# HGRN2 mixer rework: event order within a head, decay exponentials moved to PSUM, 64-wide score blocks, and a new interleave of the Vector engine's steps

A Trainium2 kernel in raw Bass, reviewed for correctness before it was run.

## The reference

~~~python
import jax, jax.numpy as jnp
from jax import lax
import numpy as np
D_MODEL = 1024
BATCH = 1
SEQ = 512
DEPTH = 1
HGRN_HEADS = 4
HGRN_HEAD_DIM = 128
HGRN_WIDTH = HGRN_HEADS * HGRN_HEAD_DIM
HGRN_CHUNK = 64
FOX_HEADS = 8
FOX_HEAD_DIM = 64
FOX_WIDTH = FOX_HEADS * FOX_HEAD_DIM
FOX_QBLOCK = 128
PEER_HEADS = 8
PEER_DK = 256
PEER_DK_HALF = PEER_DK // 2
N_KEYS = 128
N_EXPERTS = N_KEYS * N_KEYS
PEER_TOPK = 16
PEER_CHUNK = 128
RMS_EPS = 1e-6
_IN_SIZES = (HGRN_WIDTH, HGRN_WIDTH, HGRN_WIDTH, HGRN_WIDTH,
             FOX_WIDTH, FOX_WIDTH, FOX_WIDTH, FOX_HEADS,
             D_MODEL, D_MODEL)
IN_WIDTH = sum(_IN_SIZES)
IN_SPLITS = tuple(int(v) for v in np.cumsum(_IN_SIZES)[:-1])
kernel_name = "hgrn2_fox_gated_peer_block"
def rms_norm(x, w):
    xf = x.astype(jnp.float32)
    y = xf * lax.rsqrt(jnp.mean(xf * xf, axis=-1, keepdims=True) + RMS_EPS)
    return (y * w.astype(jnp.float32)).astype(x.dtype)
def hgrn2_mixer(q, f_logit, i, g, lb, norm_w):
    B, S, _ = q.shape
    C, H, dh = HGRN_CHUNK, HGRN_HEADS, HGRN_HEAD_DIM
    n_chunks = S // C
    f32 = jnp.float32
    qf = jax.nn.silu(q.astype(f32))
    f = lb + (1.0 - lb) * jax.nn.sigmoid(f_logit.astype(f32))
    log_f = jnp.log(f)
    k = 1.0 - f
    def to_chunks(t):
        return t.reshape(B, n_chunks, C, H, dh).transpose(1, 0, 3, 2, 4)
    qc, kc, vc, lfc = to_chunks(qf), to_chunks(k), to_chunks(i.astype(f32)), to_chunks(log_f)
    causal = jnp.tril(jnp.ones((C, C), dtype=bool))
    def step(state, inp):
        qb, kb, vb, lfb = inp
        cum = jnp.cumsum(lfb, axis=-2)
        diff = cum[..., :, None, :] - cum[..., None, :, :]
        decay = jnp.exp(jnp.where(causal[:, :, None], diff, -jnp.inf))
        scores = jnp.einsum('bhtk,bhsk,bhtsk->bhts', qb, kb, decay)
        o = jnp.einsum('bhts,bhsv->bhtv', scores, vb) \
            + jnp.einsum('bhtk,bhkv->bhtv', qb * jnp.exp(cum), state)
        last = cum[..., -1:, :]
        new_state = jnp.exp(last[..., 0, :])[..., None] * state \
            + jnp.einsum('bhsk,bhsv->bhkv', kb * jnp.exp(last - cum), vb)
        return new_state, o
    s0 = jnp.zeros((B, H, dh, dh), f32)
    _, o = lax.scan(step, s0, (qc, kc, vc, lfc))
    o = o.transpose(1, 0, 3, 2, 4).reshape(B, S, H, dh)
    o = o * lax.rsqrt(jnp.mean(o * o, axis=-1, keepdims=True) + RMS_EPS)
    o = o * norm_w.astype(f32).reshape(H, dh)
    o = o.reshape(B, S, HGRN_WIDTH) * jax.nn.silu(g.astype(f32))
    return o.astype(q.dtype)
def fox_attention(q, k, v, f_logit, f_bias):
    B, S, _ = q.shape
    H, dh, QB = FOX_HEADS, FOX_HEAD_DIM, FOX_QBLOCK
    nb = S // QB
    log_f = jax.nn.log_sigmoid(f_logit.astype(jnp.float32) + f_bias.astype(jnp.float32))
    c = jnp.cumsum(log_f, axis=1).transpose(0, 2, 1)
    scale = dh ** -0.5
    qh = q.reshape(B, S, H, dh).transpose(0, 2, 1, 3) * scale
    kh = k.reshape(B, S, H, dh).transpose(0, 2, 1, 3)
    vh = v.reshape(B, S, H, dh).transpose(0, 2, 1, 3)
    q_blocks = qh.reshape(B, H, nb, QB, dh).transpose(2, 0, 1, 3, 4)
    cq_blocks = c.reshape(B, H, nb, QB).transpose(2, 0, 1, 3)
    key_pos = jnp.arange(S)
    def block(args):
        qb, cqb, bi = args
        s = jnp.einsum('bhqd,bhkd->bhqk', qb, kh).astype(jnp.float32)
        s = s + cqb[..., :, None] - c[..., None, :]
        q_pos = bi * QB + jnp.arange(QB)
        mask = key_pos[None, :] <= q_pos[:, None]
        p = jax.nn.softmax(jnp.where(mask, s, -jnp.inf), axis=-1)
        return jnp.einsum('bhqk,bhkd->bhqd', p.astype(vh.dtype), vh)
    o = lax.map(block, (q_blocks, cq_blocks, jnp.arange(nb)))
    return o.transpose(1, 0, 3, 2, 4).reshape(B, S, FOX_WIDTH)
def peer_ffn(x, w_q, sub_keys, u_table, v_table):
    B, S, D = x.shape
    T = B * S
    xt = x.reshape(T, D)
    q = (xt @ w_q).reshape(T, PEER_HEADS, 2, PEER_DK_HALF)
    s = jnp.einsum('thpd,hpnd->thpn', q, sub_keys).astype(jnp.float32)
    s1, i1 = lax.top_k(s[:, :, 0], PEER_TOPK)
    s2, i2 = lax.top_k(s[:, :, 1], PEER_TOPK)
    cand = (s1[..., :, None] + s2[..., None, :]).reshape(T, PEER_HEADS, PEER_TOPK * PEER_TOPK)
    cand_idx = (i1[..., :, None] * N_KEYS + i2[..., None, :]).reshape(T, PEER_HEADS, PEER_TOPK * PEER_TOPK)
    top_s, pos = lax.top_k(cand, PEER_TOPK)
    idx = jnp.take_along_axis(cand_idx, pos, axis=-1)
    gates = jax.nn.softmax(top_s, axis=-1).astype(x.dtype)
    nc = T // PEER_CHUNK
    HK = PEER_HEADS * PEER_TOPK
    def chunk(args):
        xc, ic, gc = args
        u = u_table[ic]
        a = jax.nn.gelu(jnp.einsum('cd,ced->ce', xc, u), approximate=False) * gc
        return jnp.einsum('ce,ced->cd', a, v_table[ic])
    out = lax.map(chunk, (xt.reshape(nc, PEER_CHUNK, D),
                          idx.reshape(nc, PEER_CHUNK, HK),
                          gates.reshape(nc, PEER_CHUNK, HK)))
    return out.reshape(B, S, D)
def setup_inputs(seed: int = 0) -> dict:
    key = jax.random.key(seed)
    ks = jax.random.split(key, 16)
    f32 = jnp.float32
    nrm = lambda k, shape, s: jax.random.normal(k, shape, f32) * s
    return {
        "x": nrm(ks[0], (BATCH, SEQ, D_MODEL), 1.0),
        "norm_mix_w": 1.0 + nrm(ks[1], (DEPTH, D_MODEL), 0.02),
        "w_in": nrm(ks[2], (DEPTH, D_MODEL, IN_WIDTH), D_MODEL ** -0.5),
        "hgrn_lb_logits": nrm(ks[3], (DEPTH + 1, HGRN_WIDTH), 0.5),
        "hgrn_norm_w": 1.0 + nrm(ks[4], (DEPTH, HGRN_WIDTH), 0.02),
        "fox_f_bias": 2.0 + nrm(ks[5], (DEPTH, FOX_HEADS), 0.5),
        "w_branch_hgrn": nrm(ks[6], (DEPTH, HGRN_WIDTH, D_MODEL), HGRN_WIDTH ** -0.5),
        "w_branch_fox": nrm(ks[7], (DEPTH, FOX_WIDTH, D_MODEL), FOX_WIDTH ** -0.5),
        "w_out": nrm(ks[8], (DEPTH, D_MODEL, D_MODEL), D_MODEL ** -0.5),
        "norm_ffn_w": 1.0 + nrm(ks[9], (DEPTH, D_MODEL), 0.02),
        "peer_w_q": nrm(ks[10], (DEPTH, D_MODEL, PEER_HEADS * PEER_DK), D_MODEL ** -0.5),
        "peer_sub_keys": nrm(ks[11], (DEPTH, PEER_HEADS, 2, N_KEYS, PEER_DK_HALF), PEER_DK_HALF ** -0.5),
        "peer_u": nrm(ks[12], (DEPTH, N_EXPERTS, D_MODEL), D_MODEL ** -0.5),
        "peer_v": nrm(ks[13], (DEPTH, N_EXPERTS, D_MODEL), 0.5),
        "norm_final_w": 1.0 + nrm(ks[14], (D_MODEL,), 0.02),
    }
def reference(x, norm_mix_w, w_in, hgrn_lb_logits, hgrn_norm_w, fox_f_bias, w_branch_hgrn,
              w_branch_fox, w_out, norm_ffn_w, peer_w_q, peer_sub_keys, peer_u, peer_v,
              norm_final_w):
    lb_all = jnp.cumsum(jax.nn.softmax(hgrn_lb_logits.astype(jnp.float32), axis=0), axis=0)
    h = x
    for l in range(DEPTH):
        xn = rms_norm(h, norm_mix_w[l])
        proj = xn @ w_in[l]
        hq, hf, hi, hg, fq, fk, fv, ff, ga, gb = jnp.split(proj, IN_SPLITS, axis=-1)
        a = hgrn2_mixer(hq, hf, hi, hg, lb_all[l], hgrn_norm_w[l])
        b = fox_attention(fq, fk, fv, ff, fox_f_bias[l])
        merged = jax.nn.sigmoid(ga) * (a @ w_branch_hgrn[l]) \
            + jax.nn.sigmoid(gb) * (b @ w_branch_fox[l])
        h = h + merged @ w_out[l]
        h = h + peer_ffn(rms_norm(h, norm_ffn_w[l]), peer_w_q[l], peer_sub_keys[l],
                         peer_u[l], peer_v[l])
    return rms_norm(h, norm_final_w)
_drawn_inputs = setup_inputs
def setup_inputs(seed=0):
    import zlib
    import numpy as np
    out = dict(_drawn_inputs(seed))
    spreads = {}
    factors = {'hgrn_norm_w': 3.012, 'norm_final_w': 2.874}
    for name, (base, spread) in spreads.items():
        noise = np.random.default_rng([zlib.crc32(name.encode()), seed]).standard_normal(out[name].shape)
        drawn = base * np.exp(spread * noise) if base else spread * noise
        out[name] = __import__('jax').numpy.asarray(drawn.astype(out[name].dtype))
    for name, factor in factors.items():
        out[name] = (out[name] * factor).astype(out[name].dtype)
    return out
~~~

## The kernel before

This version passed the check below.

Parts that the change does not touch are left out, as marked.

~~~python
import concourse.bass as bass
from concourse import mybir
from contextlib import ExitStack
F32 = mybir.dt.float32
F32R = mybir.dt.float32r
BF16 = mybir.dt.bfloat16
U32 = mybir.dt.uint32
ALU = mybir.AluOpType
ACT = mybir.ActivationFunctionType
AX = mybir.AxisListType
P = 128
D = 1024
T = 512
KD = D // P
NT = T // P
HH, HF = 4, 8
DHF = 64
FR = 64 + HF
PH = 8
NK = 128
NC = NK
TOPK = 16
EPS = 1e-6
W = KD * P
LOWEST = -3.0e38
RAW, SPL, RING = 4, 8, 4
LEAD = 4
EARLY = 2
LOAD_LEAD = 7
COL_HF = [512 + P * i for i in range(4)]
COL_HQ = [P * i for i in range(4)]
COL_HI = [1024 + P * i for i in range(4)]
COL_FV = [3072 + P * i for i in range(4)]
COL_FF = [None]
COL_FQ = [2048 + P * i for i in range(4)]
COL_FK = [2560 + P * i for i in range(4)]
COL_GATES = [3592 + P * i for i in range(16)]
COL_HG = [1536 + P * i for i in range(4)]
COLS = COL_HF + COL_HQ + COL_HI + COL_FV + COL_FF + COL_FQ + COL_FK + COL_GATES[:12] + COL_HG + COL_GATES[12:]
N_IN = len(COLS)
HF0, HQ0, HI0, FV0, FF0, FQ0, FK0, GA0, HG0 = 0, 4, 8, 12, 16, 17, 21, 25, 37
BR0 = N_IN
WO0 = BR0 + KD
WQ0 = WO0 + KD
NQ = PH * 2
U0 = WQ0 + NQ
V0 = U0 + NC
N_UNITS = V0 + NC
LEVELS = 7
EV_DIAG, EV_OFFX, EV_OFFY, EV_OUT, EV = 7, 8, 9, 10, 11
HG_STEP0 = 10
FX_STEP0 = 32
ON_STEP = [HG_STEP0 + (EV * (h + 1) - 1) // 2 for h in range(HH)]
ROOT_STEP = 34
ROW_STEP = [35, 36, 38, 39]
FIRST = 6
PAIRS_FX = HF // 2
SCORES_STEP = [FX_STEP0] + [FX_STEP0 + 3 * p - 1 for p in range(1, PAIRS_FX)]
BLOCKS = [(0, 3), (0, 2), (0, 0), (1, 3), (1, 2), (1, 0), (0, 1), (1, 1)]
BLOCK_MAX = [1, 3, 3, 4, 6, 6, 7, 8]
P_AT = {3: 0, 2: 512, 0: 896, 1: 1024}
PT_AT = {0: 0, 1: 512, 3: 896, 2: 1024}
TB = 32
QUAD = 4
TS = 3
DT = T - P
S0 = TS * P
TILES = [3, 0, 1, 2]
SLOTS = PH * TOPK
ROWS = 6
NQUAD = DT // QUAD
HOTS = 4
PAIRS = 3
AWS = 3
LAST = 2
WARM = 6
def exp_events(e):
    return (e // EV) * 8 + min(e % EV, 7) + (1 if e % EV > EV_OFFX else 0)
def gate_no(n):
    if GA0 <= n < HG0:
        return n - GA0
    return n - GA0 - 4 if HG0 + 4 <= n < N_IN else None
def hgrn_slots(n):
    lo = 2 * (n - HG_STEP0)
    return [e for e in (lo, lo + 1) if 0 <= e < EV * HH]
def exp_slot(e):
    return ((e // EV) * LEVELS + e % EV) % 3
def spl_slot(n):
    return n % SPL if n < U0 else n % RING
def spl_before(n):
    return max([m for m in range(max(0, n - SPL), n) if spl_slot(m) == spl_slot(n)], default=None)
def build(nc, xT, w_in, w_ff, c_head, norm_mix, lb_logits, hgrn_norm, fox_bias, w_a, w_b, w_out, norm_ffn, w_q, keys,
          u_t, u_rows, v_tab, norm_final, c_f32, c_mask, c_iota, y):
    gates_d = nc.dram_tensor("gates_raw", (16, P, T), F32, kind="Internal").ap()
    scores_d = nc.dram_tensor("key_scores", (NT, P, NQ, NK), F32, kind="Internal").ap()
    gelu_d = nc.dram_tensor("gelu_ux", (NC, P, DT), F32, kind="Internal").ap()
    dense_d = nc.dram_tensor("dense_gates", (DT // TB, P, NC * TB), F32, kind="Internal").ap()
    outer = ExitStack()
    def sb(ctx, name, shape, dt=F32):
        return ctx.enter_context(nc.sbuf_tensor(name, shape, dt))
    def sem(name):
        return outer.enter_context(nc.semaphore(name))
    with outer:
        raw = sb(outer, "raw", [P, RAW, W])
        spl_a = sb(outer, "spl_a", [P, 2, RING, W], F32R)
        act = sb(outer, "act", [P, 2, KD, T], F32R)
        ab = sb(outer, "ab", [P, KD, T])
        cst = sb(outer, "cst", [P, 3, P])
        nrm = sb(outer, "nrm", [P, 16, KD])
        ident, ones = cst[:, 0, :], cst[:, 2, :]
        bank = [outer.enter_context(nc.psum_tensor(f"bank{i}", [P, T], F32)) for i in range(6)]
        x_rows = outer.enter_context(nc.psum_tensor("x_rows", [P, 2, T], F32))
# ... lines 113 to 157 left out
        def split_hi(eng, n):
            s = n % RAW
            eng.wait_ge(unit_loaded[s], 16 * loads_before(n, s))
            if spl_before(n) is not None:
                eng.wait_ge(unit_used, last_step(spl_before(n)) + 1)
            eng.activation(spl(n, 0, slice(0, W)), raw[:, s, :], ACT.Copy).then_inc(hi_done, 1)
        def split_lo(eng, n):
            eng.wait_ge(hi_done, n + 1)
            eng.tensor_tensor(spl(n, 1, slice(0, W)), raw[:, n % RAW, :],
                              spl(n, 0, slice(0, W)).bitcast(F32), ALU.subtract).then_inc(lo_done, 1)
        def passes(out, w_hi, w_lo, x_hi, x_lo, first, last):
            nc.tensor.matmul(out, w_hi, x_hi, start=first, stop=False)
            nc.tensor.matmul(out, w_hi, x_lo, start=False, stop=False)
            return nc.tensor.matmul(out, w_lo, x_hi, start=False, stop=last)
        def unit_product(out, n, src, chunks=None, cols=slice(0, T)):
            for k in range(KD):
                if chunks:
# ... lines 175 to 180 left out
        with ctx:
# ... lines 182 to 233 left out
            def pbank(n):
                return bank[n] if n < FIRST else bank[n % 2]
            def level_view(buf, h_size):
                return buf.rearrange("p (b u x) -> p b u x", u=2, x=h_size)
            def sync_mixers(sp):
# ... lines 239 to 265 left out
            def gpsimd_mixers(pool):
                pool.memset(stat[:, :, :], 1.0).then_inc(pool_zero, 1)
                pool.memset(s_diag[:, :, :], 0.0).then_inc(pool_zero, 1)
                pool.wait_ge(consts_in, 16)
                pool.tensor_copy(masked[:, :, :], cst[:, 0:2, :]).then_inc(pool_zero, 1)
# ... lines 271 to 283 left out
                for n in range(N_IN):
# ... lines 285 to 295 left out
                    if n == FF0 + 5:
# ... lines 297 to 303 left out
                        link(pool.tensor_copy(negc3[64:FR, :], negc[64:FR, :]))
                        pool.nop(nofuse=True).then_inc(c_ready, 1)
            def fox_scores(a, i):
                if i == 3:
# ... lines 308 to 319 left out
            def fox_probs_t(a, j):
                if a == 1 and j == 2:
                    return lev[:, 2, 0:256]
                return [probs_t, probs_tb][a][:, PT_AT[j]:PT_AT[j] + (NT - j) * P]
            def act_fox_exp(act_e, p):
                if p:
                    act_e.wait_ge(fx_tr, 5 * p)
                for b, (a, i) in enumerate(BLOCKS):
                    act_e.wait_ge(fx_max, 8 * p + BLOCK_MAX[b])
                    act_e.activation(fox_probs(a, i), fox_scores(a, i), ACT.Exp, bias=stat[:, 0, b:b + 1],
                                     accum_out=stat[:, 1, b:b + 1]).then_inc(fx_exp, 1)
            def act_fox_trout(act_e, p):
                if p:
                    act_e.wait_ge(fx_pv, p)
                for a in range(2):
                    for x in range(2):
                        act_e.wait_ge(fx_tr, 5 * p + 2 * a + x + 1)
                        act_e.activation([probs_t, probs_tb][a][:, x * T:(x + 1) * T],
                                         bank[[4 + x, 2 + x][a]][:, :], ACT.Copy).then_inc(fx_trout, 1)
                act_e.wait_ge(fx_tr, 5 * p + 5)
                for a in range(2):
                    act_e.activation(fox_probs_t(a, 2), fox_tr_bank(a, 2), ACT.Copy).then_inc(fx_trout, 1)
            def hgrn_exp(act_e, e):
                if e >= EV * HH:
                    return
                h, l = divmod(e, EV)
                if l < LEVELS:
                    b = exp_slot(e)
                    act_e.wait_ge(hg_diff, h * LEVELS + l + 1)
                    act_e.activation(lev[:, b, :], lev[:, b, :], ACT.Exp).then_inc(hg_exp, 1)
                elif l == EV_OFFX:
                    if h == 0:
                        act_e.wait_ge(f_scan, HH)
                    if h >= 1:
                        act_e.wait_ge(hg_mm, EV * (h - 1) + EV_OFFY + 1)
                    c = cum[:, h, :].rearrange("p (i x) -> p i x", i=NT)
                    act_e.activation(off_q[:, 0:2, :], c[:, 1:3, :], ACT.Exp)
                    act_e.activation(off_q[:, 3, :], c[:, 3, :], ACT.Exp)
                    for i, slot in ((0, 3), (1, 1), (2, 2)):
                        act_e.activation(off_k[:, slot, :], c[:, i, :], ACT.Exp,
                                         bias=c[:, i, P - 1:P], scale=-1.0)
                    act_e.activation(etot[:, 0:2], c[:, 1:3, P - 1], ACT.Exp).then_inc(hg_exp, 1)
            def unit_of_step(n):
                if n < HG_STEP0:
                    return n + LEAD + 2
                return n + LEAD if n >= HG_STEP0 + 2 else None
            def scalar_mixers(act_e):
                act_e.wait_ge(pool_zero, 1)
# ... lines 368 to 385 left out
                act_e.wait_ge(mean_ready, 1)
                act_e.activation(lev[:, 1, :], lev[:, 0, :], ACT.Sqrt).then_inc(root_ready, 1)
                act_e.wait_ge(lb_diff, 1)
                act_e.activation(lbt[:, 2:4, :], lbt[:, 2:4, :], ACT.Exp).then_inc(lb_exp, 1)
                for n in range(N_IN):
                    if n >= EARLY and unit_of_step(n) is not None:
# ... lines 392 to 395 left out
                    if n < HQ0:
                        act_e.wait_ge(proj_out[n % 2], n // 2 + 1)
                        act_e.activation(kk[:, n, :], kk[:, n, :], ACT.Sigmoid).then_inc(f_sig, 1)
                    elif n < HI0:
                        act_e.wait_ge(proj_out[n % 2], n // 2 + 1)
                        if n - HQ0 >= 2:
                            act_e.wait_ge(q_done, n - HQ0 - 1)
                        act_e.activation(lev[:, n % 2, :], ab[:, n - HQ0, :], ACT.Sigmoid).then_inc(sig_ready, 1)
                    elif n < FF0:
                        i = n % 4
# ... lines 406 to 411 left out
                    elif HG0 <= n < HG0 + 4:
                        h = n - HG0
                        act_e.wait_ge(proj_out[n % 2], n // 2 + 1)
                        if h >= 2:
                            act_e.wait_ge(g_done, h - 1)
                        act_e.activation(lev[:, n % 2, :], kk[:, h, :], ACT.Sigmoid).then_inc(sig_ready, 1)
                    if n == HI0 - 1:
                        for h in range(HH):
                            act_e.wait_ge(f_ready, h + 1)
                            act_e.activation(cum[:, h, :], cum[:, h, :], ACT.Ln).then_inc(logf_ready, 1)
                    if n == HG_STEP0 - 1:
                        hgrn_exp(act_e, 0)
# ... lines 424 to 426 left out
                    if n == FF0 + 2:
                        act_e.wait_ge(ff_abs, 1)
                        act_e.activation(ff[:, 1, :], ff[:, 1, :], ACT.Exp).then_inc(achain, 1)
                        act_e.wait_ge(achain, 1)
                        act_e.activation(ff[:, 1, :], ff[:, 1, :], ACT.Ln, bias=1.0).then_inc(ff_soft, 1)
                    if n in SCORES_STEP:
                        act_fox_exp(act_e, SCORES_STEP.index(n))
                    if n - 1 in ON_STEP:
                        h = ON_STEP.index(n - 1)
                        act_e.wait_ge(hg_post, EV * (h + 1))
                        act_e.activation(kk[:, h, :], ab[:, h, :], ACT.Square).then_inc(on_sq, 1)
                    if n == ROOT_STEP:
                        for h in range(HH):
                            act_e.wait_ge(on_mean, h + 1)
                            act_e.activation(cum[:, h, :], cum[:, h, :], ACT.Sqrt).then_inc(on_root, 1)
            def vector_mixers(dve):
                steps = [0]
# ... lines 444 to 460 left out
                dve.wait_ge(small_in, 16 * 4)
                link(dve.tensor_tensor(lbt[:, 4, :], lbt[:, 0, :], lbt[:, 1, :], ALU.max))
                link(dve.tensor_tensor(lbt[:, 2, :], lbt[:, 0, :], lbt[:, 4, :], ALU.subtract))
                dve.tensor_tensor(lbt[:, 3, :], lbt[:, 1, :], lbt[:, 4, :], ALU.subtract).then_inc(lb_diff, 1)
                dve.wait_ge(mean_mm, 1)
                dve.tensor_scalar(lev[:, 0, :], bank[6][:, :], 1.0 / D, EPS, ALU.mult, ALU.add) \
                    .then_inc(mean_ready, 1)
                dve.wait_ge(root_ready, 1)
                dve.reciprocal(rs[:, :], lev[:, 1, :]).then_inc(rs_ready, 1)
                dve.wait_ge(rs_ready, 1)
                dve.wait_ge(lb_exp, 1)
                link(dve.tensor_tensor(lbt[:, 5, :], lbt[:, 2, :], lbt[:, 3, :], ALU.add))
                link(dve.reciprocal(lbt[:, 6, :], lbt[:, 5, :]))
                link(dve.tensor_tensor(lbt[:, 4, :], lbt[:, 2, :], lbt[:, 6, :], ALU.mult))
                link(dve.tensor_scalar(lbt[:, 5, :], lbt[:, 4, :], -1.0, 1.0, ALU.mult, ALU.add))
                link(dve.tensor_scalar(lbt[:, 6, :], lbt[:, 5, :], -1.0, None, ALU.mult))
                def pre1(e):
                    if e >= EV * HH or e % EV >= LEVELS:
                        return
                    h, l = divmod(e, EV)
                    hs = 64 >> l
                    c = level_view(cum[:, h, :], hs)
                    o = level_view(lev[:, exp_slot(e), :], hs)
                    mid = c[:, :, 0, hs - 1:hs].to_broadcast([P, T // (2 * hs), hs])
                    dve.tensor_tensor(o[:, :, 1, :], c[:, :, 1, :], mid, ALU.subtract)
                    dve.tensor_tensor(o[:, :, 0, :], mid, c[:, :, 0, :], ALU.subtract).then_inc(hg_diff, 1)
                def pre2(e):
                    if e >= EV * HH:
                        return
                    h, l = divmod(e, EV)
                    if l < LEVELS:
                        hs = 64 >> l
                        o = level_view(lev[:, exp_slot(e), :], hs)
                        q = level_view(ab[:, h, :], hs)
                        k = level_view(kk[:, h, :], hs)
                        dve.wait_ge(hg_exp, exp_events(e) + 1)
                        dve.tensor_tensor(o[:, :, 1, :], o[:, :, 1, :], q[:, :, 1, :], ALU.mult)
                        dve.tensor_tensor(o[:, :, 0, :], o[:, :, 0, :], k[:, :, 0, :], ALU.mult) \
                            .then_inc(hg_pre, 1)
                    elif l == EV_OFFX:
                        q = ab[:, h, :].rearrange("p (i x) -> p i x", i=NT)
                        k = kk[:, h, :].rearrange("p (i x) -> p i x", i=NT)
                        dve.wait_ge(hg_exp, exp_events(e) + 1)
                        dve.tensor_tensor(off_q[:, 0:2, :], off_q[:, 0:2, :], q[:, 1:3, :], ALU.mult)
                        dve.tensor_tensor(off_q[:, 3, :], off_q[:, 3, :], q[:, 3, :], ALU.mult)
                        dve.tensor_tensor(off_k[:, 1:3, :], off_k[:, 1:3, :], k[:, 1:3, :], ALU.mult)
                        link(dve.tensor_tensor(off_k[:, 3, :], off_k[:, 3, :], k[:, 0, :], ALU.mult))
                        dve.tensor_scalar(off_q[:, 2, :], off_q[:, 3, :], etot[:, 1:2], None, ALU.mult)
                        dve.tensor_scalar(off_k[:, 0, :], off_k[:, 3, :], etot[:, 0:1], None, ALU.mult) \
                            .then_inc(hg_pre, 1)
                def post(e):
                    h, l = divmod(e, EV)
                    b = bank[2 + e % 2]
                    dve.wait_ge(hg_mm, e + 1)
                    if l <= EV_DIAG:
                        if e >= 1:
                            dve.wait_ge(hg_post, e)
                        ins = dve.copy_predicated(s_diag[:, :, :],
                                                  masks[:, l:l + 1, :].to_broadcast([P, NT, P]),
                                                  b[:, :].rearrange("p (i x) -> p i x", i=NT))
                    elif l == EV_OFFX:
                        ins = dve.tensor_copy(s_off[:, 0:4, :], b[:, :].rearrange("p (i x) -> p i x", i=NT))
                    elif l == EV_OFFY:
                        ins = dve.tensor_copy(s_off[:, 4:6, :],
                                              b[:, 0:2 * P].rearrange("p (i x) -> p i x", i=2))
                    else:
                        ins = dve.tensor_copy(ab[:, h, :], b[:, :])
                    ins.then_inc(hg_post, 1)
                def fox_norm(p):
                    dve.wait_ge(fx_score, p + 1)
                    for b, (a, i) in enumerate(BLOCKS):
                        dve.tensor_reduce(stat[:, 0, b:b + 1], fox_scores(a, i), AX.X, ALU.max, negate=True) \
                            .then_inc(fx_max, 1)
                    fox_scale(p, 0)
                    if p == 0:
                        fox_scale(p, 1)
                def fox_scale(p, half):
                    of = slice(4 * half, 4 * half + 4)
                    dve.wait_ge(fx_exp, 8 * p + 4 * half + 4)
                    link(dve.reciprocal(stat[:, 2, of], stat[:, 1, of]))
                    for b in range(4 * half, 4 * half + 4):
                        x = fox_probs(*BLOCKS[b])
                        dve.tensor_scalar(x, x, stat[:, 2, b:b + 1], None, ALU.mult).then_inc(fx_norm, 1)
                def fox_out(p):
                    dve.wait_ge(fx_pv, p + 1)
                    dve.tensor_copy(ab[:, 4 + p, :], bank[7][:, :]).then_inc(fx_out, 1)
                for n in range(N_IN):
                    pr = pbank(n)
                    if n - 3 in ON_STEP:
                        h = ON_STEP.index(n - 3)
                        dve.wait_ge(on_mm, h + 1)
                        dve.tensor_scalar(cum[:, h, :], bank[4 + h][:, :], 1.0 / P, EPS,
                                          ALU.mult, ALU.add).then_inc(on_mean, 1)
                    for e in hgrn_slots(n):
                        pre2(e + 1)
                        pre1(e + 2)
                        post(e)
                    if n - 1 in SCORES_STEP[1:]:
                        fox_scale(SCORES_STEP.index(n - 1), 1)
                    if n == N_IN - 1:
                        for k in range(KD):
                            dve.wait_ge(ab_hi, k + 1)
                            dve.tensor_tensor(abs_[:, 1, k, :], ab[:, k, :], abs_[:, 0, k, :].bitcast(F32),
                                              ALU.subtract).then_inc(ab_lo, 1)
                    if not HI0 <= n < FF0:
                        dve.wait_ge(unit_used, n + 1)
                    if n < HQ0:
                        dve.tensor_tensor(kk[:, n, :], pr[:, :], rs[:, :], ALU.mult).then_inc(proj_out[n % 2], 1)
                    elif n < HI0:
                        dve.tensor_tensor(ab[:, n - HQ0, :], pr[:, :], rs[:, :], ALU.mult) \
                            .then_inc(proj_out[n % 2], 1)
                    elif n == FF0:
                        dve.tensor_tensor(ff[:, 0, :], pr[0:FR, :], rs[0:FR, :], ALU.mult) \
                            .then_inc(proj_out[n % 2], 1)
                    elif FQ0 <= n < FK0:
                        dve.scalar_tensor_tensor(out=ab[:, 4 + n - FQ0, :], in0=pr[:, :], scalar=DHF ** -0.5,
                                                 in1=rs[:, :], op0=ALU.mult, op1=ALU.mult) \
                            .then_inc(proj_out[n % 2], 1)
                    elif FK0 <= n < GA0:
                        dve.tensor_tensor(fk[:, n - FK0, :], pr[:, :], rs[:, :], ALU.mult) \
                            .then_inc(proj_out[n % 2], 1)
                    elif gate_no(n) is not None:
                        g = gate_no(n)
                        if g >= 2:
# ... lines 585 to 606 left out
                    if n == HI0 - 1:
                        dve.wait_ge(pool_zero, 4)
                        dve.wait_ge(consts_in, 16)
                        for h in range(HH):
# ... lines 611 to 614 left out
                            ins.then_inc(f_scan, 1)
                        dve.wait_ge(f_scan, HH)
                    if n == FF0 + 5:
                        dve.wait_ge(ff_log, 1)
                        dve.tensor_tensor_scan(negc[:, :], ff[:, 1, :], ff[:, 0, :], 0.0,
                                               ALU.mult, ALU.subtract).then_inc(ff_scan, 1)
                    if n == HG_STEP0 - 1:
                        dve.wait_ge(q_done, HH)
                        pre1(0)
                        pre1(1)
# ... lines 625 to 637 left out
                    if HG0 < n <= HG0 + 4:
                        h = n - 1 - HG0
                        dve.wait_ge(sig_ready, 4 + h + 1)
                        link(dve.tensor_tensor(lev[:, (n - 1) % 2, :], kk[:, h, :], lev[:, (n - 1) % 2, :], ALU.mult))
                        dve.tensor_tensor(ab[:, h, :], ab[:, h, :], lev[:, (n - 1) % 2, :], ALU.mult) \
                            .then_inc(g_done, 1)
            def tensor_mixers(pe):
                def project(n):
# ... lines 646 to 648 left out
                    out = pbank(n)[:, :]
                    if HI0 <= n < FF0:
                        i, s0 = n % 4, (n & ~3) % SPL
                        t = slice(i * P, (i + 1) * P)
                        half = spl_a if s0 < RING else spl_b
                        for k in range(KD):
                            c = slice(k * P, (k + 1) * P)
                            ins = passes(out, act[:, 0, k, t], act[:, 1, k, t], half[:, 0, :, c],
                                         half[:, 1, :, c], k == 0, k == KD - 1)
                    else:
                        ins = unit_product(out, n, act, (pe, xw_lo) if n == 0 else None)
                    ins.then_inc(unit_used, 1)
                def hgrn_mm(e):
                    h, l = divmod(e, EV)
                    b = bank[2 + e % 2]
                    if e >= 2:
                        pe.wait_ge(hg_post, e - 1)
                    hs = slice(h * P, (h + 1) * P)
                    if l < LEVELS:
                        pe.wait_ge(hg_pre, exp_events(e) + 1)
                        f = lev[:, exp_slot(e), :]
                        for i in range(NT):
                            c = slice(i * P, (i + 1) * P)
                            ins = nc.tensor.matmul(b[:, c], f[:, c], f[:, c], start=True, stop=True)
                    elif l == EV_DIAG:
                        for i in range(NT):
                            c = slice(i * P, (i + 1) * P)
                            ins = nc.tensor.matmul(b[:, c], kk[:, h, c], ab[:, h, c], start=True, stop=True)
                    elif l == EV_OFFX:
                        pe.wait_ge(hg_pre, exp_events(e) + 1)
                        for cols, s, q in ((slice(0, P), 3, slice(0, 1)), (slice(P, 3 * P), 0, slice(1, 3)),
                                           (slice(3 * P, T), 2, slice(3, 4))):
                            ins = nc.tensor.matmul(b[:, cols], off_k[:, s, :], off_q[:, q, :],
                                                   start=True, stop=True)
                    elif l == EV_OFFY:
                        ins = nc.tensor.matmul(b[:, 0:2 * P], off_k[:, 1, :], off_q[:, 1:3, :],
                                               start=True, stop=True)
                    else:
                        pe.wait_ge(hg_post, e)
                        nc.tensor.matmul(b[:, 0:P], hv[:, 0, hs], s_diag[:, 0, :], start=True, stop=False)
                        nc.tensor.matmul(b[:, P:T], hv[:, 0, hs], s_off[:, 0:3, :], start=False, stop=False)
                        nc.tensor.matmul(b[:, P:2 * P], hv[:, 1, hs], s_diag[:, 1, :], start=False, stop=False)
                        nc.tensor.matmul(b[:, 2 * P:T], hv[:, 1, hs], s_off[:, 4:6, :], start=False, stop=False)
                        nc.tensor.matmul(b[:, 2 * P:3 * P], hv[:, 2, hs], s_diag[:, 2, :],
                                         start=False, stop=False)
                        nc.tensor.matmul(b[:, 3 * P:T], hv[:, 2, hs], s_off[:, 3, :], start=False, stop=False)
                        ins = nc.tensor.matmul(b[:, 3 * P:T], hv[:, 3, hs], s_diag[:, 3, :],
                                               start=False, stop=True)
                    ins.then_inc(hg_mm, 1)
                def fox_scores_mm(p):
                    if p == 0:
                        pe.wait_ge(c_ready, 2)
                        pe.wait_ge(on_mean, HH - 1)
                        pe.wait_ge(hg_post, EV * HH)
                    else:
                        pe.wait_ge(fx_trout, 6 * p)
                    for a in range(2):
                        for i in (3, 2, 0, 1):
                            if p and (a, i) == (1, 1):
                                pe.wait_ge(fx_out, p)
                            o = fox_scores(a, i)
                            nc.tensor.matmul(o, head_row[:, 2 * p + a, :], negc3[:, 0:(i + 1) * P],
                                             start=i != 0, stop=False)
                            nc.tensor.matmul(o[:, i * P:(i + 1) * P], masked[:, 0, :], masked[:, 1, :],
                                             start=False, stop=False)
                    for i in (3, 2, 0, 1):
                        for a in range(2):
                            rows = slice(DHF * a, DHF * (a + 1))
                            ext = (i + 1) * P
                            ins = nc.tensor.matmul(fox_scores(a, i), ab[rows, 4 + p, i * P:ext],
                                                   fk[rows, p, 0:ext], start=False, stop=i != 2)
                    ins.then_inc(fx_score, 1)
                def fox_transposes(p):
# ... lines 722 to 729 left out
                def fox_pv(p):
                    pe.wait_ge(fx_trout, 6 * (p + 1))
                    if p == 0:
                        pe.wait_ge(on_mean, HH)
                    for j in range(NT):
                        for a in range(2):
# ... lines 736 to 743 left out
                for n in range(N_IN):
                    project(n)
                    if n == 2:
                        pe.wait_ge(consts_in, 16)
                        pe.wait_ge(sum_ready, KD - 1)
                        nc.tensor.matmul(bank[6][:, :], ones, kc[:, 0, :], start=True, stop=True).then_inc(mean_mm, 1)
                    if n == FIRST - 1:
                        pe.wait_ge(rs_ready, 1)
                        for i in range(NT):
                            c = slice(i * P, (i + 1) * P)
                            ins = nc.tensor.transpose(bank[7][:, c], rs[:, c], ident)
                        ins.then_inc(rs_tr, 1)
                    for e in hgrn_slots(n):
                        hgrn_mm(e)
                    p, part = divmod(n - FX_STEP0, 3)
                    if part == 1 and 0 <= p < PAIRS_FX:
                        fox_transposes(p)
                    if part == 2 and 0 <= p < PAIRS_FX:
                        fox_pv(p)
                    if n in SCORES_STEP:
                        fox_scores_mm(SCORES_STEP.index(n))
                    if n - 2 in ON_STEP:
                        h = ON_STEP.index(n - 2)
                        pe.wait_ge(on_sq, h + 1)
                        nc.tensor.matmul(bank[4 + h][:, :], ones, kk[:, h, :], start=True, stop=True) \
                            .then_inc(on_mm, 1)
        ctx = ExitStack()
        with ctx:
            abs_ = sb(ctx, "ab_split", [P, 2, KD, T], F32R)
            gate = sb(ctx, "gate", [P, 2, 2, T])
            part = sb(ctx, "part", [P, 2, T])
            mbuf = sb(ctx, "mbuf", [P, 2, T])
            xbuf = sb(ctx, "xbuf", [P, 2, T])
            sqb = sb(ctx, "sqb", [P, 2, T])
            nb = sb(ctx, "nb", [P, 2, T])
            scs = sb(ctx, "scs", [P, 2, NT, NK])
            key_t = sb(ctx, "key_t", [P, NQ, NK])
            qt = sb(ctx, "qt", [P, 2, T])
# ... lines 782 to 830 left out
            def scalar_queries(act_e):
                for k in range(KD):
                    act_e.wait_ge(g_done, k + 1 if k < HH else HH)
                    if k >= HH:
                        act_e.wait_ge(fx_out, k - HH + 1)
                    act_e.activation(abs_[:, 0, k, :], ab[:, k, :], ACT.Copy).then_inc(ab_hi, 1)
                for n in range(BR0, U0):
                    split_hi(act_e, n + LEAD)
# ... lines 839 to 845 left out
                    elif n < WQ0:
                        c = n - WO0
                        act_e.wait_ge(h_ready, c + 1)
                        if c >= 2:
                            act_e.wait_ge(h_ms, c - 1)
                        act_e.activation(sqb[:, c % 2, :], ab[:, c, :], ACT.Square).then_inc(h_sq, 1)
                        act_e.wait_ge(hw_ready, c + 1)
                        act_e.activation(abs_[:, 0, c, :], mbuf[:, c % 2, :], ACT.Copy).then_inc(hw_hi, 1)
# ... lines 854 to 861 left out
            def vector_queries(dve):
# ... lines 863 to 888 left out
                dve.wait_ge(h_ms, KD)
                dve.tensor_scalar(nb[:, 0, :], bank[6][:, :], 1.0 / D, EPS, ALU.mult, ALU.add).then_inc(h_mean, 1)
                dve.wait_ge(h_root, 1)
                dve.reciprocal(nb[:, 0, :], nb[:, 1, :]).then_inc(mchain, 1)
# ... lines 893 to 919 left out
            def tensor_queries(pe):
# ... lines 921 to 963 left out
                for j in range(NQ):
                    n = WQ0 + j
                    pe.wait_ge(lo_done, n + 1)
                    if j >= 2:
                        pe.wait_ge(qt_ready, j - 1)
                    unit_product(bank[j % 2][:, :], n, abs_, (pe, hw_lo) if j == 0 else None).then_inc(unit_used, 1)
                    if j == 0:
                        mean_square(KD - 2)
# ... lines 972 to 1044 left out
        with ctx:
# ... lines 1046 to 1083 left out
            GATES_MIX_AT, GELU_MIX_AT = [119, 122], [120, 123]
            FINAL_W_AT = 110
            SCORES_AT = [0, 0, 0, 8, 14, 19, 24, 30, 35, 41, 46, 52, 58, 64, 70, 76]
            EXP_AT = [22, 45, 67, 89]
            SLOTS_AT = [None, 47, 70, 89]
            GATHER_AT = [6, 6, 6, 7, 8, 8, 10, 11, 13, 14, 15, 16, 17, 18, 20, 21, 22, 23, 24, 25, 26, 27, 28, 28,
# ... lines 1090 to 1095 left out
            PAIR_DOTS = [0, 2, 4, 4, 6, 6, 6, 6, 6, 4, 4, 4, 4, 4, 4, 4]
            PAIR_QUADS = [0, 0, 0, 0, 0, 0, 0, 0, 0, 8, 8, 8, 8, 8, 8, 8]
            PIECES = 8
# ... lines 1099 to 1110 left out
            ROW_STEPS = 122
            block = ctx.enter_context(nc.Block())
            @block.sync
            def _(sp):
# ... lines 1115 to 1126 left out
                for j in range(2 * NC):
# ... lines 1128 to 1140 left out
                    if j == FINAL_W_AT:
                        sp.wait_ge(tk_slots, NT)
                        sp.dma_start(lists[:, :], norm_final).then_inc(final_in, 16)
                    part_no = (j - NC) // 4 + 2
# ... lines 1145 to 1150 left out
                for i in range(TS):
                    for half in range(2):
# ... lines 1153 to 1156 left out
                        sp.dma_start(y[i * P:(i + 1) * P, half * T:(half + 1) * T],
                                     rows[:, i, half * T:(half + 1) * T]).then_inc(stored, 16)
                sp.wait_ge(stored, 16 * (2 * TS + 1))
            @block.gpsimd
# ... lines 1161 to 1243 left out
            def _(dve):
                count = [0]
                made = [0, 0]
                def mark(ins):
                    count[0] += 1
                    ins.then_inc(tchain, 1)
                def settle(hold=False):
                    dve.wait_ge(tchain, count[0])
                    if hold:
# ... lines 1253 to 1379 left out
                def add_row(g):
# ... lines 1381 to 1387 left out
                    elif s == 1:
                        dve.tensor_scalar(acc[:, 1, :], row, a_row[:, 1:2], None, ALU.mult).then_inc(row_used, 1)
                    else:
                        dve.wait_ge(row_used, g - 1)
# ... lines 1392 to 1460 left out
            def _(pe):
# ... lines 1462 to 1479 left out
                for j in range(NC):
                    n = U0 + j
                    pe.wait_ge(lo_done, n + 1)
                    if j >= 2:
                        pe.wait_ge(z_free, j - 1)
                    unit_product(bank[j % 2][:, 0:DT], n, act, cols=slice(0, DT)).then_inc(unit_used, 1)
                    for q in range(NQUAD):
                        if quad_chunk(q) != j:
# ... lines 1488 to 1505 left out
                pe.wait_ge(row_used, SLOTS)
                residual([x_rows[:, 0, :], x_rows[:, 1, :]], TS, True).then_inc(row_h, 1)
                for j in range(NC - LAST):
                    expert_ready_for(j)
# ... lines 1510 to 1520 left out
def kernel(x, norm_mix_w, w_in, hgrn_lb_logits, hgrn_norm_w, fox_f_bias, w_branch_hgrn, w_branch_fox,
# ... lines 1522 to 1567 left out
    args = {n: nc.dram_tensor("in_" + n, a.shape, mybir.dt.from_np(a.dtype), kind="ExternalInput").ap()
            for n, a in arrays.items()}
    y = nc.dram_tensor("out_y", (T, D), F32, kind="ExternalOutput").ap()
# ... lines 1571 to 1574 left out
~~~

## The change

The change shortens the HGRN2 part of the mixer phase. Each head now runs its cross-block events first, then the seven decay levels, the diagonal and the output. The output event can therefore issue its cross-block products before waiting for the last diagonal update. Decay differences and their exponentials live in PSUM banks 5 to 7, closer to the Scalar engine, and the product with q and k goes to the SBUF ring `lev`. Score matmuls compute only the 64-wide blocks that the masks keep, and the Vector engine prepares the next events before it evacuates the current ones.

~~~diff
--- before.py
+++ after.py
@@ -46,9 +46,10 @@
 U0 = WQ0 + NQ
 V0 = U0 + NC
 N_UNITS = V0 + NC
 LEVELS = 7
-EV_DIAG, EV_OFFX, EV_OFFY, EV_OUT, EV = 7, 8, 9, 10, 11
+HGRN_HALF = 64
+EV_OFFX, EV_OFFY, EV_LEVEL, EV_DIAG, EV_OUT, EV = 0, 1, 2, 9, 10, 11
 HG_STEP0 = 10
 FX_STEP0 = 32
 ON_STEP = [HG_STEP0 + (EV * (h + 1) - 1) // 2 for h in range(HH)]
 ROOT_STEP = 34
@@ -74,18 +75,21 @@
 AWS = 3
 LAST = 2
 WARM = 6
 def exp_events(e):
-    return (e // EV) * 8 + min(e % EV, 7) + (1 if e % EV > EV_OFFX else 0)
+    return (e // EV) * (LEVELS + 1) + min(e % EV, 1) + min(max(e % EV - EV_LEVEL, 0), LEVELS)
+def level_of(e):
+    l = e % EV - EV_LEVEL
+    return l if e < EV * HH and 0 <= l < LEVELS else None
 def gate_no(n):
     if GA0 <= n < HG0:
         return n - GA0
     return n - GA0 - 4 if HG0 + 4 <= n < N_IN else None
 def hgrn_slots(n):
     lo = 2 * (n - HG_STEP0)
     return [e for e in (lo, lo + 1) if 0 <= e < EV * HH]
 def exp_slot(e):
-    return ((e // EV) * LEVELS + e % EV) % 3
+    return ((e // EV) * LEVELS + level_of(e)) % 3
 def spl_slot(n):
     return n % SPL if n < U0 else n % RING
 def spl_before(n):
     return max([m for m in range(max(0, n - SPL), n) if spl_slot(m) == spl_slot(n)], default=None)
@@ -338,17 +342,21 @@
                                          bank[[4 + x, 2 + x][a]][:, :], ACT.Copy).then_inc(fx_trout, 1)
                 act_e.wait_ge(fx_tr, 5 * p + 5)
                 for a in range(2):
                     act_e.activation(fox_probs_t(a, 2), fox_tr_bank(a, 2), ACT.Copy).then_inc(fx_trout, 1)
+            def mean_bank(h):
+                return bank[4 if h < HH - 1 else 7][:, :]
+            def decay_bank(e):
+                return bank[5 + exp_slot(e)][:, :]
             def hgrn_exp(act_e, e):
                 if e >= EV * HH:
                     return
-                h, l = divmod(e, EV)
-                if l < LEVELS:
-                    b = exp_slot(e)
-                    act_e.wait_ge(hg_diff, h * LEVELS + l + 1)
-                    act_e.activation(lev[:, b, :], lev[:, b, :], ACT.Exp).then_inc(hg_exp, 1)
-                elif l == EV_OFFX:
+                h, kind = divmod(e, EV)
+                if level_of(e) is not None:
+                    decay = decay_bank(e)
+                    act_e.wait_ge(hg_diff, h * LEVELS + level_of(e) + 1)
+                    act_e.activation(decay, decay, ACT.Exp).then_inc(hg_exp, 1)
+                elif kind == EV_OFFX:
                     if h == 0:
                         act_e.wait_ge(f_scan, HH)
                     if h >= 1:
                         act_e.wait_ge(hg_mm, EV * (h - 1) + EV_OFFY + 1)
@@ -474,31 +482,32 @@
                 link(dve.tensor_tensor(lbt[:, 4, :], lbt[:, 2, :], lbt[:, 6, :], ALU.mult))
                 link(dve.tensor_scalar(lbt[:, 5, :], lbt[:, 4, :], -1.0, 1.0, ALU.mult, ALU.add))
                 link(dve.tensor_scalar(lbt[:, 6, :], lbt[:, 5, :], -1.0, None, ALU.mult))
                 def pre1(e):
-                    if e >= EV * HH or e % EV >= LEVELS:
+                    l = level_of(e)
+                    if l is None:
                         return
-                    h, l = divmod(e, EV)
                     hs = 64 >> l
-                    c = level_view(cum[:, h, :], hs)
-                    o = level_view(lev[:, exp_slot(e), :], hs)
+                    c = level_view(cum[:, e // EV, :], hs)
+                    o = level_view(decay_bank(e), hs)
                     mid = c[:, :, 0, hs - 1:hs].to_broadcast([P, T // (2 * hs), hs])
                     dve.tensor_tensor(o[:, :, 1, :], c[:, :, 1, :], mid, ALU.subtract)
                     dve.tensor_tensor(o[:, :, 0, :], mid, c[:, :, 0, :], ALU.subtract).then_inc(hg_diff, 1)
                 def pre2(e):
                     if e >= EV * HH:
                         return
-                    h, l = divmod(e, EV)
-                    if l < LEVELS:
+                    h, l = e // EV, level_of(e)
+                    if l is not None:
                         hs = 64 >> l
+                        d = level_view(decay_bank(e), hs)
                         o = level_view(lev[:, exp_slot(e), :], hs)
                         q = level_view(ab[:, h, :], hs)
                         k = level_view(kk[:, h, :], hs)
                         dve.wait_ge(hg_exp, exp_events(e) + 1)
-                        dve.tensor_tensor(o[:, :, 1, :], o[:, :, 1, :], q[:, :, 1, :], ALU.mult)
-                        dve.tensor_tensor(o[:, :, 0, :], o[:, :, 0, :], k[:, :, 0, :], ALU.mult) \
+                        dve.tensor_tensor(o[:, :, 1, :], d[:, :, 1, :], q[:, :, 1, :], ALU.mult)
+                        dve.tensor_tensor(o[:, :, 0, :], d[:, :, 0, :], k[:, :, 0, :], ALU.mult) \
                             .then_inc(hg_pre, 1)
-                    elif l == EV_OFFX:
+                    elif e % EV == EV_OFFX:
                         q = ab[:, h, :].rearrange("p (i x) -> p i x", i=NT)
                         k = kk[:, h, :].rearrange("p (i x) -> p i x", i=NT)
                         dve.wait_ge(hg_exp, exp_events(e) + 1)
                         dve.tensor_tensor(off_q[:, 0:2, :], off_q[:, 0:2, :], q[:, 1:3, :], ALU.mult)
@@ -508,20 +517,20 @@
                         dve.tensor_scalar(off_q[:, 2, :], off_q[:, 3, :], etot[:, 1:2], None, ALU.mult)
                         dve.tensor_scalar(off_k[:, 0, :], off_k[:, 3, :], etot[:, 0:1], None, ALU.mult) \
                             .then_inc(hg_pre, 1)
                 def post(e):
-                    h, l = divmod(e, EV)
+                    h, kind = divmod(e, EV)
                     b = bank[2 + e % 2]
                     dve.wait_ge(hg_mm, e + 1)
-                    if l <= EV_DIAG:
-                        if e >= 1:
-                            dve.wait_ge(hg_post, e)
+                    if EV_LEVEL <= kind <= EV_DIAG:
+                        dve.wait_ge(hg_post, e)
+                        m = kind - EV_LEVEL
                         ins = dve.copy_predicated(s_diag[:, :, :],
-                                                  masks[:, l:l + 1, :].to_broadcast([P, NT, P]),
+                                                  masks[:, m:m + 1, :].to_broadcast([P, NT, P]),
                                                   b[:, :].rearrange("p (i x) -> p i x", i=NT))
-                    elif l == EV_OFFX:
+                    elif kind == EV_OFFX:
                         ins = dve.tensor_copy(s_off[:, 0:4, :], b[:, :].rearrange("p (i x) -> p i x", i=NT))
-                    elif l == EV_OFFY:
+                    elif kind == EV_OFFY:
                         ins = dve.tensor_copy(s_off[:, 4:6, :],
                                               b[:, 0:2 * P].rearrange("p (i x) -> p i x", i=2))
                     else:
                         ins = dve.tensor_copy(ab[:, h, :], b[:, :])
@@ -548,14 +557,18 @@
                     pr = pbank(n)
                     if n - 3 in ON_STEP:
                         h = ON_STEP.index(n - 3)
                         dve.wait_ge(on_mm, h + 1)
-                        dve.tensor_scalar(cum[:, h, :], bank[4 + h][:, :], 1.0 / P, EPS,
+                        dve.tensor_scalar(cum[:, h, :], mean_bank(h), 1.0 / P, EPS,
                                           ALU.mult, ALU.add).then_inc(on_mean, 1)
-                    for e in hgrn_slots(n):
-                        pre2(e + 1)
-                        pre1(e + 2)
-                        post(e)
+                    if hgrn_slots(n):
+                        e0, e1 = hgrn_slots(n)
+                        pre2(e1)
+                        pre1(e0 + 2)
+                        pre1(e1 + 2)
+                        pre2(e0 + 2)
+                        post(e0)
+                        post(e1)
                     if n - 1 in SCORES_STEP[1:]:
                         fox_scale(SCORES_STEP.index(n - 1), 1)
                     if n == N_IN - 1:
                         for k in range(KD):
@@ -657,44 +670,49 @@
                                          half[:, 1, :, c], k == 0, k == KD - 1)
                     else:
                         ins = unit_product(out, n, act, (pe, xw_lo) if n == 0 else None)
                     ins.then_inc(unit_used, 1)
+                def half_blocks(b, k, q):
+                    for i in range(T // HGRN_HALF):
+                        c = slice(i * HGRN_HALF, (i + 1) * HGRN_HALF)
+                        rows = slice(i % 2 * HGRN_HALF, (i % 2 + 1) * HGRN_HALF)
+                        ins = nc.tensor.matmul(b[rows, c], k[:, c], q[:, c], start=True, stop=True)
+                    return ins
                 def hgrn_mm(e):
-                    h, l = divmod(e, EV)
+                    h, kind = divmod(e, EV)
                     b = bank[2 + e % 2]
                     if e >= 2:
                         pe.wait_ge(hg_post, e - 1)
                     hs = slice(h * P, (h + 1) * P)
-                    if l < LEVELS:
+                    if level_of(e) is not None:
                         pe.wait_ge(hg_pre, exp_events(e) + 1)
                         f = lev[:, exp_slot(e), :]
-                        for i in range(NT):
-                            c = slice(i * P, (i + 1) * P)
-                            ins = nc.tensor.matmul(b[:, c], f[:, c], f[:, c], start=True, stop=True)
-                    elif l == EV_DIAG:
-                        for i in range(NT):
-                            c = slice(i * P, (i + 1) * P)
-                            ins = nc.tensor.matmul(b[:, c], kk[:, h, c], ab[:, h, c], start=True, stop=True)
-                    elif l == EV_OFFX:
+                        if level_of(e) == 0:
+                            for i in range(NT):
+                                key, query = slice(i * P, i * P + HGRN_HALF), slice(i * P + HGRN_HALF, (i + 1) * P)
+                                ins = nc.tensor.matmul(b[0:HGRN_HALF, query], f[:, key], f[:, query],
+                                                       start=True, stop=True)
+                        else:
+                            ins = half_blocks(b, f, f)
+                    elif kind == EV_DIAG:
+                        ins = half_blocks(b, kk[:, h, :], ab[:, h, :])
+                    elif kind == EV_OFFX:
                         pe.wait_ge(hg_pre, exp_events(e) + 1)
                         for cols, s, q in ((slice(0, P), 3, slice(0, 1)), (slice(P, 3 * P), 0, slice(1, 3)),
                                            (slice(3 * P, T), 2, slice(3, 4))):
                             ins = nc.tensor.matmul(b[:, cols], off_k[:, s, :], off_q[:, q, :],
                                                    start=True, stop=True)
-                    elif l == EV_OFFY:
+                    elif kind == EV_OFFY:
                         ins = nc.tensor.matmul(b[:, 0:2 * P], off_k[:, 1, :], off_q[:, 1:3, :],
                                                start=True, stop=True)
                     else:
+                        nc.tensor.matmul(b[:, P:T], hv[:, 0, hs], s_off[:, 0:3, :], start=True, stop=False)
+                        nc.tensor.matmul(b[:, 2 * P:T], hv[:, 1, hs], s_off[:, 4:6, :], start=False, stop=False)
+                        nc.tensor.matmul(b[:, 3 * P:T], hv[:, 2, hs], s_off[:, 3, :], start=False, stop=False)
                         pe.wait_ge(hg_post, e)
-                        nc.tensor.matmul(b[:, 0:P], hv[:, 0, hs], s_diag[:, 0, :], start=True, stop=False)
-                        nc.tensor.matmul(b[:, P:T], hv[:, 0, hs], s_off[:, 0:3, :], start=False, stop=False)
-                        nc.tensor.matmul(b[:, P:2 * P], hv[:, 1, hs], s_diag[:, 1, :], start=False, stop=False)
-                        nc.tensor.matmul(b[:, 2 * P:T], hv[:, 1, hs], s_off[:, 4:6, :], start=False, stop=False)
-                        nc.tensor.matmul(b[:, 2 * P:3 * P], hv[:, 2, hs], s_diag[:, 2, :],
-                                         start=False, stop=False)
-                        nc.tensor.matmul(b[:, 3 * P:T], hv[:, 2, hs], s_off[:, 3, :], start=False, stop=False)
-                        ins = nc.tensor.matmul(b[:, 3 * P:T], hv[:, 3, hs], s_diag[:, 3, :],
-                                               start=False, stop=True)
+                        for i in range(NT):
+                            ins = nc.tensor.matmul(b[:, i * P:(i + 1) * P], hv[:, i, hs], s_diag[:, i, :],
+                                                   start=False, stop=i == NT - 1)
                     ins.then_inc(hg_mm, 1)
                 def fox_scores_mm(p):
                     if p == 0:
                         pe.wait_ge(c_ready, 2)
@@ -764,9 +782,11 @@
                         fox_scores_mm(SCORES_STEP.index(n))
                     if n - 2 in ON_STEP:
                         h = ON_STEP.index(n - 2)
                         pe.wait_ge(on_sq, h + 1)
-                        nc.tensor.matmul(bank[4 + h][:, :], ones, kk[:, h, :], start=True, stop=True) \
+                        if h >= 1:
+                            pe.wait_ge(on_mean, h)
+                        nc.tensor.matmul(mean_bank(h), ones, kk[:, h, :], start=True, stop=True) \
                             .then_inc(on_mm, 1)
         ctx = ExitStack()
         with ctx:
             abs_ = sb(ctx, "ab_split", [P, 2, KD, T], F32R)
~~~

## The check

The check is the build for the chip, then a run in the instruction-level simulator with its race detector on. The run must end, and the outputs must be finite and agree with the reference within bounds. The ways it can end:

A. it passes
B. a data race: two accesses to the same memory (SBUF, PSUM or DRAM) that nothing orders, a PSUM bank conflict among them
C. a semaphore race: a wait that different increments can meet, or an increment or clear that is not ordered with a wait and can change what the wait sees
D. deadlock or hang: instructions wait on each other for ever, whether the build finds the cycle, the simulator stops, or the run times out
E. NaN or inf turns up in an output or on the way
F. wrong values: finite, but they differ from the reference by more than the check allows
G. a read of memory that was never written or still holds another tile's data, or an access out of bounds
H. the build refuses the kernel: no space, an operand or instruction that the hardware rules do not allow, or a check of the builder such as low-precision accumulation
I. the chip stops the program with an error

## The review, before the run

**Event numbering.** Kinds are OFFX 0, OFFY 1, levels 2–8, DIAG 9, OUT 10. `exp_events` gives 0 for OFFX, 1 for OFFY and level 0, 7 for level 6, and 8 for DIAG and OUT. With 8 per head, this matches the increments of `hg_exp` and `hg_pre`. `hg_diff` is awaited at `h * LEVELS + level_of(e) + 1`, and `pre1` runs in ascending order. Steps 10–31 hold exactly 44 events, so `e0, e1 = hgrn_slots(n)` always unpacks. `pre2` covers 1,2 then 3,4 and so on; `pre2(0)` must come from the omitted lines at step 9, as the old schedule also needed.

**`lev` ring (DVE writes, PE reads).** `pre2(e0+2)` overwrites the slot of event e0-1. `post(e0-1)` in the previous step already waited for `hg_mm >= e0`. `pre2(e1)` overwrites the slot of e0-2, which is also finished. Safe.

**Decay banks 5–7.** `pre1` writes, ACT exponentiates in place after `hg_diff`, and `pre2` reads after `hg_exp`. `pre1(e0+3)` reuses the bank that `pre2(e0)` read one step earlier. No semaphore orders that pair; it is a write after a read on one in-order engine, with several instructions between. Each DVE instruction has at most one PSUM input, and all PSUM writes are fp32.

**Other users of those banks.** Bank 5 held unit 5's projection and bank 6 the mean square; DVE consumed both long before step 10. Means for heads 0–2 now share bank 4, guarded by `pe.wait_ge(on_mean, h)`; head 3 keeps bank 7 at step 33, after the last decay. `fox_scores_mm(0)` waits for `on_mean >= 3` and `hg_post >= 44`, and PE has already waited for the last `hg_pre`.

**Least trusted place.** Bank 7 also receives the `rs` transposes at step 5, and their reader is in omitted lines. DVE first writes bank 7 as a decay bank in `pre1(4)` at step 11. If ACT read the scale column directly from PSUM through step 15, this would race. The Trainium skill's page on ScalarE activation tables lists scale pointers as SBUF pointers, so an early copy is likelier. Such a copy is ordered through `hg_exp` if ACT makes it.

**Stale PSUM under `copy_predicated`.** Level 0 writes rows 0–63 by the query half; other levels and DIAG write the two 64×64 diagonal squares of each block. Masks for hs ≤ 32 lie inside those squares, and level 0's mask lies in its quarter. `m = kind - EV_LEVEL` maps DIAG to mask 7. Unselected bytes are old but finite, because banks 2 and 3 were filled by projections 2 and 3. Output rows start at 0 or 64, which are legal column tiles.

**OUT accumulation.** The first matmul writes `b[:, P:T]` with `start=True` and clears the bank's bits in all four quadrants. The later `b[:, 0:P]` with `start=False` therefore overwrites and the other columns add, as the Trainium skill's PSUM page describes. The early `s_off` reads need posts 0 and 1 of the head; `hg_post >= e-1` covers them. `hv` was finished by step 11, and later projections waited for its `proj_out`.

**`off_q`, `off_k`, `s_off`, `s_diag`.** ACT waits for the previous head's OFFY through `hg_mm`. For head 0 it waits on `f_scan`. `post(OFFX)` of the next head waits for a matmul that follows OUT. Safe.

**Deadlock.** `pre2(e0+2)` now precedes `post(e0)`. It needs ACT's exponential of the same step. Before that, ACT needs at most PE's projection n, which depends on posts of step n-1 or earlier. OUT as e1 waits for `post(e0)`, which DVE reaches without waiting on OUT. `ON_STEP` waits come after the exponentials. No cycle found.

**Numerics.** All exponents remain non-positive; only the summation order in OUT changes.

A 74%, B 12%, C 1%, D 4%, E 2%, F 3%, G 2%, H 2%, I 0%

Forecast: A

## The result

The version failed with a data race.

~~~text
RaceCondition: Single-core race (core 0)
WRITE(bank5) without proper synchronization with prior op READ(bank5) which is DVE instruction #75, but this WRITE is only synchronized with DVE instructions through #74.
Prior Instruction I-1333 : DVE TensorTensor wait:S[hg_exp]>=2 out=[dt.float32@lev_set+64:[[1536, 128], [128, 4], [1, 64]]] in=[dt.float32@bank5_set+64:[[512, 128], [128, 4], [1, 64]], dt.float32@ab_set+64:[[4096, 128], [128, 4], [1, 64]]] op=AluOpType.mult 
Current Instruction I-1344 : DVE TensorTensor out=[dt.float32@bank5_set+8:[[512, 128], [16, 32], [1, 8]]] in=[dt.float32@kc_set+2056:[[4096, 128], [16, 32], [1, 8]], dt.float32@kc_set+2055:[[4096, 128], [16, 32], [0, 8]]] op=AluOpType.subtract 
~~~

## The repair

A later version passed the same check. Against the failing version:

~~~diff
--- before.py
+++ after.py
@@ -484,18 +484,20 @@
                 link(dve.tensor_scalar(lbt[:, 6, :], lbt[:, 5, :], -1.0, None, ALU.mult))
                 def pre1(e):
                     l = level_of(e)
                     if l is None:
                         return
                     hs = 64 >> l
                     c = level_view(cum[:, e // EV, :], hs)
                     o = level_view(decay_bank(e), hs)
                     mid = c[:, :, 0, hs - 1:hs].to_broadcast([P, T // (2 * hs), hs])
+                    if exp_events(e) >= 3:
+                        dve.wait_ge(hg_pre, exp_events(e) - 2)
                     dve.tensor_tensor(o[:, :, 1, :], c[:, :, 1, :], mid, ALU.subtract)
                     dve.tensor_tensor(o[:, :, 0, :], mid, c[:, :, 0, :], ALU.subtract).then_inc(hg_diff, 1)
                 def pre2(e):
                     if e >= EV * HH:
                         return
                     h, l = e // EV, level_of(e)
                     if l is not None:
                         hs = 64 >> l
                         d = level_view(decay_bank(e), hs)
~~~

## Why

The race is on the decay banks. `pre1` writes a bank through `o = level_view(decay_bank(e), hs)`. ACT exponentiates it in place, and `pre2` reads it through `d = level_view(decay_bank(e), hs)`. Three banks serve the levels in turn (`5 + exp_slot(e)`), so level l+3 overwrites the bank that level l used.

**Matching the tool's pair to the code.**
- The prior instruction writes `lev` at offset 64 in runs of 64, reads bank 5, and waits for `hg_exp` at 2. That is hs = 64, which is level 0, and `exp_events(2) + 1` is 2. It is therefore the first multiply of `pre2(2)`.
- The current instruction writes bank 5 at offset 8 in runs of 8. That is hs = 8, which is level 3. It is therefore the first subtract of `pre1(5)`, with slot 3 % 3 = 0.

**The order on DVE.**
1. Step 10 (e0 = 0, e1 = 1) issues `pre1(2)`, `pre1(3)`, `pre2(2)`, `post(0)`, `post(1)`.
2. Step 11 (e0 = 2, e1 = 3) issues `pre2(3)`, `pre1(4)`, `pre1(5)`, and only later `post(2)`.

**The DVE waits shown between the read and the write.**
- `hg_mm` at 1 and at 2 carry what PE waited for in events 0 and 1, which in the shown code is `hg_pre` at 1, raised before `pre2(2)`.
- `hg_exp` at 3, in `pre2(3)`, proves that ACT saw `hg_diff` at 2. That is the second subtract of `pre1(3)`, directly before `pre2(2)`. It fits the message, which counts DVE as synchronized through #74 while the read is #75.

Proof that `pre2(2)` finished comes later. `hg_exp` at 4, in `pre2(4)`, shows that ACT saw `hg_diff` at 3, which `pre1(4)` raises after `pre2(2)`. `hg_mm` at 3, in `post(2)`, shows it through `hg_pre` at 2 and the event 2 matmul. DVE reaches both waits after `pre1(5)`.

**What the reordering lost.** The old loop ran `pre1(e + 2)` after `post(e - 1)`, which had waited for the matmul of the event whose slot was reused. The new loop hoists `pre1(e1 + 2)` above `post(e0)`. Event e0+3 reuses the bank of event e0, whose matmul DVE has not yet waited for. `pre1(e0 + 2)` is still covered, because `post(e0 - 1)` belongs to the step before. In head 2 the same hole recurs at events 24 and 27, on bank 7.

**The repair.** It adds `dve.wait_ge(hg_pre, exp_events(e) - 2)` before the two writes.
- For level l of head h the wait value is 8h + l - 1. The `hg_pre` count after `pre2` of level l-3 is 8h + 2 + (l - 3), the same number. For event 5 it is 2.
- At the start of a later head the wait asks for one count more than needed, since OFFX also increments. DVE has issued that increment earlier in its own program, so the wait cannot block for ever.
- The first multiply of `pre2` carries no increment. The second does, and comes after it on the same in-order engine.

This is a real ordering by a semaphore on the reader's completion, so it cures the race and does not merely hide it. Both added lines belong to it. The new event numbering, the 64-wide blocks, the OUT accumulation and the shared mean bank are untouched by the repair and passed with it.

The failing run does not show whether the simulator would have computed wrong values; it stopped at the race.

## On a chip

Probably little or no harm. The Trainium skill's VectorE page reports stale data for a same-engine read after a write with no semaphore, and one intervening DVE op removed it; here the hazard is a write after a read with at least seven DVE instructions between by the shown code. No page measures this write-after-read case, so the silicon's behaviour is not settled.

## The review in hindsight

The review found the exact pair and dismissed it. It wrote: "No semaphore orders that pair; it is a write after a read on one in-order engine, with several instructions between." It then gave A 74% and B 12%.

The unchecked step was to treat in-order issue on one engine as an ordering the race detector accepts. The check runs with that detector on, and it reported this pair, which had no semaphore chain between completion and reuse, although at least seven DVE instructions stand between.

The kernel itself hinted at this. DVE waits for its own earlier work in `dve.wait_ge(hg_post, e)` before each `copy_predicated`, in `dve.wait_ge(rs_ready, 1)` right after the reciprocal that raises it, and apparently in the `link(...)` chains, whose definition is left out. The old slot reuse was also covered, through `hg_mm`.

The review did that closing work for `lev`, where it quoted `hg_mm >= e0`. The same question asked of the decay banks gives `hg_exp` at 4 in `pre2(4)` and `hg_mm` at 3 in `post(2)` as the first proofs in the shown code, and both waits come after `pre1(5)`.

It placed least trust in bank 7's earlier reader. The repaired version passes without touching that, so the doubt was unfounded.

## What to carry to other kernels

When a loop's steps are reordered so that a producer runs ahead of the wait that used to follow the previous consumer, recompute for each ring slot which wait proves the last reader done before the next write. Do this for buffers that one engine both reads and rewrites: program order on that engine did not satisfy the race detector here. If a data buffer is split in two, check each half separately, because a wait that protects one ring may come too late for the other. "No semaphore orders this pair" is a finding to close with a wait.
